# A change to a kernel

A Trainium2 kernel in raw Bass. Each change is traced through the code before it is run; then its result is given, and at the end why.

## The inputs

From the reference program:

~~~python
D_MODEL = 1024
BATCH = 1
SEQ = 256
DEPTH = 2
DEC_BATCH = 8
DEC_SEQ = 8
PAST_LEN = 1024
PAGE_SIZE = 128
F32 = jnp.float32
RMS_EPS = 1e-6
CONV_WIDTH = 4
SSD_HEADS = 8
SSD_HEAD_DIM = 64
SSD_INNER = SSD_HEADS * SSD_HEAD_DIM
SSD_GROUPS = 2
SSD_STATE = 64
SSD_CONV_DIM = SSD_INNER + 2 * SSD_GROUPS * SSD_STATE
SSD_CHUNK = 64
HG_HEADS = 4
HG_KEY = 128
HG_VAL = 128
HG_INNER = HG_HEADS * HG_VAL
HG_CHUNK = 16
MLA_HEADS = 8
MLA_Q_LORA = 256
MLA_KV_LORA = 256
MLA_NOPE = 64
MLA_ROPE = 32
MLA_V = 64
MLA_INNER = MLA_HEADS * MLA_V
ROPE_THETA = 10000.0
Q_BLOCK = 128
LRU_WIDTH = 512
LRU_BLOCKS = 8
LRU_BLOCK_DIM = LRU_WIDTH // LRU_BLOCKS
LRU_C = 8.0
N_BRANCH = 4
BRANCH_WIDTH = 512
IN_SIZES = (SSD_INNER, SSD_CONV_DIM, SSD_HEADS,
            HG_HEADS * HG_KEY, HG_HEADS * HG_KEY, HG_INNER, HG_INNER,
            MLA_Q_LORA, MLA_KV_LORA, MLA_ROPE,
            LRU_WIDTH, LRU_WIDTH,
            N_BRANCH * D_MODEL)
D_IN = sum(IN_SIZES)
MOE_GROUPS = 4
~~~

## The kernel

This version passes the check below. Parts that the changes do not touch are left out, as marked.

~~~python
from contextlib import ExitStack
import concourse.bass as bass
import numpy as np
from concourse import mybir
ALU = mybir.AluOpType
ACT = mybir.ActivationFunctionType
AX = mybir.AxisListType
F32 = mybir.dt.float32
I32 = mybir.dt.int32
U32 = mybir.dt.uint32
P = 128
DEPTH, D, SEQ, NB, TS = 2, 1024, 256, 8, 8
NSAMP = NB * TS
T = SEQ + NSAMP
KD = D // P
NREQ = 1 + NB
PAST, PAGE = 1024, 128
NPAGE = PAST // PAGE
EPS = 1e-6
NH, HD, NST = 8, 64, 64
HG_LEVELS = (2, 4, 8, 16, 32, 64, 128, 256)
MH, NOPE, ROPE = 8, 64, 32
ATT_SCALE = float((NOPE + ROPE) ** -0.5)
NEXP, HID = 32, 256
CAP, SLOTS = 64, 4
IN_SLOTS = 5
MAX_PASS = -(-T // CAP)
BIG = 1e30
Z0, XBC0, HQ0, HF0, HI0, HG0, QD0, KVD0, LX0, LY0, GL0 = 0, 4, 10, 14, 18, 22, 26, 28, 30, 34, 38
NPROJ = 70
C_N1, C_N2, C_BMOD, C_CW, C_CB, C_SSDN, C_HG0, C_HG1, C_SEL, C_HGN, C_QN, C_KVN, C_BR, C_BI, C_LA, C_DSK, C_DTB, C_ALOG = (
# ... lines 32 to 35 left out
        self.sem, self.n = sem, 0
    def link(self, eng, ins):
        self.n += 1
        ins.then_inc(self.sem, 1)
        eng.wait_ge(self.sem, self.n)
class Core:
    pass
def prompt(ap):
    return ap[:, :, 0:SEQ]
def sample(ap):
    return ap[:, :, SEQ:T].rearrange("p k (b t) -> p k b t", t=TS)
def mod_product(K, pe, bank, silu_c, panel, first, last):
    for q in range(4):
        mm = pe.matmul(K.ps[32 * q:32 * q + NREQ, bank, :], silu_c, panel[:, q * 512:(q + 1) * 512], start=first, stop=last)
    return mm
def spare_panel(wmod):
    return wmod[:, 2, 0:1024].rearrange("p (n c) -> p n c", n=2)
def mod_rows(K, dst, bank, part):
    for q in range(4):
        ins = K.nc.vector.tensor_copy(dst[32 * q:32 * q + NREQ, part, :], K.ps[32 * q:32 * q + NREQ, bank, :])
# ... lines 56 to 58 left out
        mm = pe.transpose(K.ps[:, bank, m * P:(m + 1) * P], rows[:, part, m * P:(m + 1) * P], K.ident[:, :])
# ... lines 60 to 67 left out
    return K.nc.vector.scalar_tensor_tensor(out=K.gain[:, n], in0=K.mod[:, 24 * n + 8:24 * n + 16, :], scalar=1.0,
                                            in1=K.cols[:, c:c + 8].unsqueeze(2).to_broadcast([P, 8, NREQ]),
                                            op0=ALU.add, op1=ALU.mult)
def load_in_panel(K, sp, l, n, j, win):
    sp.dma_start(win[:, j], K.d["w_in"][l, n].rearrange("o p k n -> p (o k) n")).then_inc(K.sem(f"in_loaded{j}"), 16)
def load_late_mod(K, sp, l, k, wmod):
    for n in range(2):
        sp.dma_start(wmod[:, n], K.d["w_mod"][l, n + 1, k].rearrange("o p n -> p (o n)")).then_inc(K.sem(f"late_loaded{n}"), 16)
# ... lines 76 to 91 stand in the diff
            act.dma_start(K.cols[:, :], K.d["cols"][l]).then_inc(s("cols_loaded"), 16)
            act.wait_ge(s("n1_inv"), 1)
            nc.scalar.activation(rstd[:, :], rstd[:, :], ACT.Sqrt).then_inc(s("n1_rstd"), 1)
        @block.tensor
        def _(pe):
            pe.wait_ge(s("n1_squares"), 1)
# ... lines 98 to 117 stand in the diff
            dve.wait_ge(s("mod_turned"), 1)
            link(mod_add_bias(K, 2, 0))
# ... lines 120 to 126 left out
def sum_over_partitions(K, pe, out, tiles, start=True):
    for n, tile in enumerate(tiles):
        mm = pe.matmul(out, K.ones[:, :], tile, start=(n == 0), stop=(n == len(tiles) - 1))
    return mm
def norm_stage(K, n, tag):
    nc, s = K.nc, K.sem
    with nc.sbuf_tensor(tag + "_rstd_row", [P, T], F32) as rstd, nc.Block(no_gpsimd_drain=True) as block:
        @block.vector
        def _(dve):
# ... lines 136 to 139 left out
            v.reciprocal(rstd[:, :], rstd[:, :]).then_inc(s(tag + "_inv"), 1)
# ... lines 141 to 147 left out
        def _(pe):
            pe.wait_ge(s(tag + "_squares"), 1)
            sum_over_partitions(K, pe, K.ps[:, 0, 0:T], [K.h[:, k, :] for k in range(KD)]).then_inc(s(tag + "_sum"), 1)
        @block.scalar
# ... lines 152 to 182 stand in the diff
                pe.wait_ge(s("silu_k_ready"), k + 1)
# ... lines 184 to 227 stand in the diff
            dve.wait_ge(s("late_turned"), 1)
# ... lines 229 to 301 stand in the diff
    SC = SEQ + P + NSAMP
    with ExitStack() as e:
        sb = lambda n, sh: e.enter_context(nc.sbuf_tensor("t_" + n, sh, F32))
        xT, bT, rT = sb("ssd_xT", [P, 3, 512]), sb("ssd_bT", [P, 3, P]), sb("ssd_rT", [P, 3, 3, NH])
# ... lines 306 to 308 left out
        E, M = sb("ssd_E", [P, 2, SC]), sb("ssd_M", [P, 2, SC])
        h0T = sb("ssd_h0T", [P, NB, 256])
# ... lines 311 to 318 stand in the diff
        def _(sp):
            sp.dma_start(h0T[:, :, :], K.d["ssm_T"][l]).then_inc(s("h0T_loaded"), 16)
            sp.dma_start(h0[:, :, :, :], K.d["ssm_P"][l]).then_inc(s("h0_loaded"), 16)
            sp.wait_ge(s("ssm_out_ready"), 1)
            sp.dma_start(K.d["o_ssm"][l], hout[:, :, :, :]).then_inc(s("ssm_stored"), 16)
            sp.wait_ge(s("ssm_stored"), 16)
# ... lines 325 to 377 left out
        def _(dve):
# ... lines 379 to 416 left out
            def pair_y(q):
# ... lines 418 to 422 left out
                v.tensor_tensor(K.proj[:, Z0 + q, :], K.proj[:, Z0 + q, :], zs[:, q, :], ALU.mult).then_inc(s("ssd_pair"), 1)
            dve.wait_ge(s("ssd_zs"), 1)
            for h in range(NH):
# ... lines 426 to 428 left out
                for r, (s0, n, t0, m, c0) in enumerate(REG):
                    ins = v.tensor_scalar(E[0:n, h % 2, c0:c0 + m], K.ps[0:n, h % 2, t0:t0 + m], rT[0:n, r, 0, h:h + 1],
                                          0.0, ALU.subtract, ALU.min)
# ... lines 432 to 435 left out
                    pair_y(h // 2 - 1)
# ... lines 437 to 443 stand in the diff
            for q in range(4):
                end = ep[:, q, :].rearrange("p (b t) -> p b t", t=TS)[:, :, TS - 1:TS].to_broadcast([P, NB, NST])
                link(v.tensor_tensor(hout[:, q, 1:NREQ, :], h0[:, q], end, ALU.mult))
                dve.wait_ge(s("ssd_state"), q + 1)
                v.tensor_tensor(hout[:, q, 1:NREQ, :], hout[:, q, 1:NREQ, :],
# ... lines 449 to 474 stand in the diff
        pe.wait_ge(s("ssd_pair"), q - 1)
    pe.wait_ge(s("ssd_M"), h + 1)
    for r, (s0, n, t0, m, c0) in enumerate(REG):
# ... lines 478 to 529 stand in the diff
    with (nc.sbuf_tensor("u_hg_D", [P, 2, 4, T], F32) as Dk, nc.sbuf_tensor("hg_mask", [P, len(HG_LEVELS) - 1, T], I32) as mask,
          nc.Block(no_gpsimd_drain=True) as block):
        q = K.proj[:, HQ0:HQ0 + 4, :]
        NL = len(HG_LEVELS)
        @block.sync
        def _(sp):
            sp.dma_start(mask[:, :, :], K.d["k_mask"]).then_inc(s("hg_mask_loaded"), 16)
# ... lines 537 to 548 left out
        def _(dve):
            v, link = nc.vector, lambda ins: K.vc.link(dve, ins)
            link(v.memset(G.A[:, :, SEQ:T], 0.0))
            def decays(n):
                L = HG_LEVELS[n]
# ... lines 554 to 588 left out
        def _(act):
            for n, L in enumerate(HG_LEVELS):
                act.wait_ge(s("hg_seg"), n + 1)
                w = Dk[:, n % 2, :, 0:width(L)]
                nc.scalar.activation(w, w, ACT.Exp).then_inc(s("hg_D"), 1)
        @block.tensor
        def _(pe):
# ... lines 596 to 599 left out
            for n, L in enumerate(HG_LEVELS):
# ... lines 601 to 603 left out
                W = Dk[:, n % 2]
# ... lines 605 to 616 left out
        sb = lambda n, sh: e.enter_context(nc.sbuf_tensor("t_" + n, sh, F32))
# ... lines 618 to 621 left out
        be, rstd = sb("hg_be", [P, 4, NB]), sb("hg_rstd", [P, 4, T])
        block = e.enter_context(nc.Block(no_gpsimd_drain=True))
# ... lines 624 to 722 left out
LN_FLOOR = 1e-18
LOG_LN_FLOOR = -41.44653167389282
# ... lines 725 to 727 left out
        sb = lambda n, sh: e.enter_context(nc.sbuf_tensor("t_" + n, sh, F32))
        wuq, wuk = sb("w_uq", [P, 2, 768]), sb("w_uk", [NOPE, MH, 256])
        sq, rstd = sb("mla_sq", [P, 4, T]), sb("mla_rstd", [P, 2, T])
        qn, rot = sb("mla_qn", [NOPE, 2, T]), sb("mla_rot", [ROPE, 2, T])
        block = e.enter_context(nc.Block(no_gpsimd_drain=True))
# ... lines 733 to 777 left out
        def _(act):
            act.wait_ge(s("mla_inv"), 1)
            nc.scalar.activation(rstd[:, :, :], rstd[:, :, :], ACT.Sqrt).then_inc(s("mla_rstd"), 1)
# ... lines 781 to 821 left out
        def _(sp):
            for g in range(2):
                load_keys(K, sp, l, g, page_numbers(K, sp, 0, g), A.keys)
# ... lines 825 to 889 left out
        def _(act):
            for n in range(2):
                act.wait_ge(s("pr_arg"), n + 1)
                w = p[:, :, 0:(n + 1) * P]
                nc.scalar.activation(w, w, ACT.Exp, scale=ATT_SCALE).then_inc(s("pr_exp"), 1)
                load_values(K, act, l, n, page_numbers(K, act, 0, n), A.values)
# ... lines 896 to 912 left out
        sb = lambda n, sh: e.enter_context(nc.sbuf_tensor("t_" + n, sh, F32))
# ... lines 914 to 919 left out
        block = e.enter_context(nc.Block(no_gpsimd_drain=True))
        rows = lambda r: slice(r * NSAMP, (r + 1) * NSAMP)
        @block.sync
        def _(sp):
            for n in range(1, PAIRS):
                for g in range(2):
                    pages = page_numbers(K, sp, n, g)
                    sp.wait_ge(s("keys_used"), 2 * n - 1 + g)
                    load_keys(K, sp, l, g, pages, A.keys)
# ... lines 929 to 1029 left out
        def _(sp):
            sp.dma_start(wuv[:, :, :, :], K.d["w_uv"][l]).then_inc(s("uv_loaded"), 16)
        @block.tensor
        def _(pe):
            pe.wait_ge(s("uv_loaded"), 16)
            for h in range(MH):
                for k in range(2):
                    mm = pe.matmul(K.ps[64 * (h % 2):64 * (h % 2) + 64, h // 2, 0:T], wuv[:, k, h, :], A.qa[:, k, h, :],
                                   start=(k == 0), stop=(k == 1))
            mm.then_inc(s("yc_done"), 1)
        @block.vector
        def _(dve):
            dve.wait_ge(s("yc_done"), 1)
            nc.vector.tensor_copy(K.proj[:, HF0:HF0 + 4, :], K.ps[:, 0:4, 0:T])
def lru_stage(K, l):
    nc, s = K.nc, K.sem
    with ExitStack() as e:
        sb = lambda n, sh: e.enter_context(nc.sbuf_tensor("t_" + n, sh, F32))
# ... lines 1048 to 1050 left out
        block = e.enter_context(nc.Block(no_gpsimd_drain=True))
        X, Y = K.proj[:, LX0:LX0 + 4, :], K.proj[:, LY0:LY0 + 4, :]
        @block.sync
        def _(sp):
            sp.dma_start(w[:, :, :, :], K.d["lru_w"][l]).then_inc(s("lru_w_loaded"), 16)
            sp.dma_start(h0[:, :, :], K.d["lru_state"][l]).then_inc(s("lru_h0_loaded"), 16)
            sp.wait_ge(s("lru_out_ready"), 1)
            sp.dma_start(K.d["o_lru"][l], hout[:, :, :]).then_inc(s("lru_stored"), 16)
            sp.wait_ge(s("lru_stored"), 16)
        @block.tensor
        def _(pe):
            pe.wait_ge(s("lru_w_loaded"), 16)
            for n in range(2):
                for c in range(4):
                    mm = pe.matmul(K.ps[:, 4 * n + c, 0:T], w[:, n, c, :], X[:, c], start=True, stop=True)
                mm.then_inc(s("lru_gates"), 1)
# ... lines 1067 to 1085 left out
        def _(dve):
# ... lines 1087 to 1110 left out
            v.tensor_copy(hout[:, :, 1:NREQ], sample(X)[:, :, :, TS - 1]).then_inc(s("lru_out_ready"), 1)
            dve.wait_ge(s("lru_gelu"), 1)
            v.tensor_tensor(Y, X, Y, ALU.mult)
def merge_stage(K, l):
    nc, s = K.nc, K.sem
    SL = 4
    SRC = (Z0, HQ0, HF0, LY0)
    with (nc.sbuf_tensor("u_wbr", [P, SL, 4, 512], F32) as wb, nc.sbuf_tensor("mg_tmp", [P, 2, T], F32) as tmp,
          nc.Block(no_gpsimd_drain=True) as block):
        @block.sync
        def _(sp):
            for n in range(12):
                if n >= SL:
                    m = n - SL + 1
# ... lines 1125 to 1135 stand in the diff
                pe.wait_ge(s(f"mg_loaded{n % SL}"), 16 * (n // SL + 1))
# ... lines 1137 to 1152 left out
        @block.vector
        def _(dve):
# ... lines 1155 to 1162 stand in the diff
                else:
                    v.tensor_tensor(tmp[:, t % 2], K.ps[:, t % 8, 0:T], K.proj[:, GL0 + t, :], ALU.mult).then_inc(s("mg_read"), 1)
                    dve.wait_ge(s("mg_read"), t + 1)
                    link(v.tensor_tensor(K.h[:, m, :], K.h[:, m, :], tmp[:, t % 2], ALU.add))
            dve.sem_inc(s("mg_merged"), 1)
# ... lines 1168 to 1179 left out
def router_stage(K, l, R):
    nc, s = K.nc, K.sem
    with ExitStack() as e:
        sb = lambda n, sh: e.enter_context(nc.sbuf_tensor("t_" + n, sh, F32))
        w, bias = sb("w_router", [P, KD, 36]), sb("b_router", [1, 36])
# ... lines 1185 to 1188 left out
        block = e.enter_context(nc.Block(no_gpsimd_drain=True))
        REG = ((0, P), (P, P), (SEQ, NSAMP))
        @block.sync
        def _(sp):
            sp.dma_start(w[:, :, :], K.d["w_router"][l]).then_inc(s("rt_w_loaded"), 16)
            sp.dma_start(bias[:, :], K.d["b_router"][l]).then_inc(s("rt_b_loaded"), 16)
# ... lines 1195 to 1219 left out
        def _(dve):
            v, link = nc.vector, lambda ins: K.vc.link(dve, ins)
            def first_max(x, mx, onehot, tmp, n):
                bc = lambda a: a.unsqueeze(2).to_broadcast([P, 3, n])
# ... lines 1224 to 1234 left out
            G, E = L[:, :, 0:4], L[:, :, 4:36].rearrange("p r (g e) -> p r g e", g=4)
# ... lines 1236 to 1295 left out
        sb = lambda n, sh: e_.enter_context(nc.sbuf_tensor("t_" + n, sh, F32))
# ... lines 1297 to 1299 left out
        block = e_.enter_context(nc.Block(no_gpsimd_drain=True))
# ... lines 1301 to 1433 left out
    flat = K.proj[:, :, :].rearrange("p n t -> p (n t)")
# ... lines 1435 to 1467 left out
        def _(pe):
            for r, (t0, n) in enumerate(((0, P), (P, P), (SEQ, NSAMP))):
                pe.wait_ge(s("rows_summed"), r + 1)
                for k in range(KD):
                    mm = pe.transpose(K.ps[:, k, t0:t0 + n], yr[0:n, 0, r, k * P:(k + 1) * P], K.ident[0:n, 0:n])
            mm.then_inc(s("moe_fm"), 1)
def build(nc, d, n_pool):
    K = Core()
    K.nc, K.d, K.n_pool = nc, d, n_pool
    with ExitStack() as ctx:
        def sb(name, shape, dt=F32):
            return ctx.enter_context(nc.sbuf_tensor("s_" + name, shape, dt))
        once = {n: ctx.enter_context(nc.semaphore(n)) for n in ("consts_loaded", "silu_c_ready")}
        K.rows_loaded = [ctx.enter_context(nc.semaphore(f"rows_loaded{r}")) for r in range(3)]
        phase_sems, phase = {}, [ExitStack()]
        def sem(name):
# ... lines 1484 to 1489 left out
                def _(sp):
                    for semaphore in (*phase_sems.values(), *K.rows_loaded):
                        sp.sem_clear(semaphore)
# ... lines 1493 to 1496 left out
        K.sem = sem
        K.ps = ctx.enter_context(nc.psum_tensor("ps", [P, 8, 512], F32))
        K.x, K.h, K.proj = sb("x", [P, KD, T]), sb("h", [P, KD, T]), sb("proj", [P, NPROJ, T])
        K.dt, K.acs, K.wend, K.krope = sb("dt", [NH, T]), sb("acs", [NH, T]), sb("wend", [NH, T]), sb("krope", [ROPE, T])
        K.acol = sb("acol", [NH, 1])
        K.cols, K.mod, K.gain = sb("cols", [P, NCOLS]), sb("mod", [P, 48, NREQ]), sb("gain", [P, 2, 8, NREQ])
        K.silu_c, K.fin, K.table = sb("silu_c", [P, KD, NREQ]), sb("fin", [P, KD]), sb("table", [1, NB * NPAGE], I32)
# ... lines 1504 to 1508 left out
        K.ident, K.ones, K.causal, K.keep = (consts[n] for n in ("ident", "ones", "causal", "keep"))
        K.selhead, K.selpair, K.ownb, K.own = (consts[n] for n in ("selhead", "selpair", "ownb", "own"))
        K.cos, K.sin, K.turn, K.eye = (consts[n] for n in ("cos", "sin", "turn", "eye"))
        K.later, K.iota, K.slot, K.first_slot = (consts[n] for n in ("later", "iota", "slot", "first_slot"))
        with nc.Block(no_gpsimd_drain=True) as block:
            @block.sync
            def _(sp):
                for dst, name in ((K.x, "x"), (K.silu_c, "c"), (K.fin, "fin"), (K.table, "table")):
                    sp.dma_start(whole(dst), d[name]).then_inc(once["consts_loaded"], 16)
                for name, dst in consts.items():
                    sp.dma_start(whole(dst), d["k_" + name]).then_inc(once["consts_loaded"], 16)
                sp.wait_ge(once["consts_loaded"], 16 * (4 + len(consts)))
            @block.scalar
            def _(act):
                act.wait_ge(once["consts_loaded"], 16 * (4 + len(consts)))
                nc.scalar.activation(K.silu_c[:, :, :], K.silu_c[:, :, :], ACT.Silu).then_inc(once["silu_c_ready"], 1)
# ... lines 1525 to 1542 stand in the diff
            with ExitStack() as e:
                A = Core()
                A.qa = e.enter_context(nc.sbuf_tensor("u_mla_qa", [P, 2, MH, T], F32))
                A.ckv = e.enter_context(nc.sbuf_tensor("u_mla_ckv", [P, 3, 256], F32))
                A.qr = K.proj[0:ROPE, HI0:HI0 + MH, :]
# ... lines 1548 to 1559 left out
                def _(sp):
                    for j in range(SLOTS):
                        load_expert(K, sp, l, slice(j, j + 1), j)
# ... lines 1563 to 1578 left out
        with nc.Block(no_gpsimd_drain=True) as block:
            @block.sync
            def _(sp):
                sp.dma_start(d["o_y"], K.h[:, :, :]).then_inc(sem("y_stored"), 16)
                sp.wait_ge(sem("y_stored"), 16)
def whole(t):
    return t[tuple(slice(None) for _ in t.shape)]
def constants():
# ... lines 1587 to 1599 left out
    keep = np.ones((P, T), f)
# ... lines 1601 to 1628 left out
    return dict(ident=np.eye(P, dtype=f), ones=np.ones((P, P), f), causal=causal, selhead=selhead, selpair=selpair,
                keep=keep, ownb=ownb, cos=cos, sin=sin, turn=turn, eye=eye, mask=mask, later=later, own=own, iota=iota, slot=slot,
# ... lines 1631 to 1635 left out
def lay_out(w):
    A = {k: np.asarray(v) for k, v in w.items()}
# ... lines 1638 to 1644 left out
    rows = lambda a: a.reshape(Lr, -1, P).transpose(0, 2, 1)
# ... lines 1646 to 1654 left out
    d["cols"] = np.concatenate([
        rows(A["norm1_g"]), rows(A["norm2_g"]), rows(A["b_mod"]), taps,
        rows(np.concatenate([A["ssd_conv_b"], A["lru_conv_b"]], axis=1)), rows(A["ssd_norm_g"]), hg0, hg1, first,
        rows(A["hg_norm_g"]), rows(A["mla_q_norm_g"]), rows(A["mla_kv_norm_g"]), rows(A["lru_b_r"]), rows(A["lru_b_i"]),
        rows(A["lru_a"]), dsk, head], axis=2)
# ... lines 1660 to 1666 stand in the diff
    S = A["state_ssm"]
# ... lines 1668 to 1709 left out
    return tuple(np.ascontiguousarray(a) for a in res)
# ... lines 1711 to 1723 left out
~~~

## The check

Each version is built for the chip and then run in the instruction-level simulator with its race detector on. The run must end, and the outputs must be finite and agree with the reference within bounds. A version can fail by a data race, a semaphore race, a deadlock, NaN or inf, wrong values, a read of memory that it has not written, or a refusal by the build. The simulator fills memory that was never written with NaN and refuses most reads of bytes that still belong to an earlier tile.

## Change 1, to the kernel above

~~~diff
--- before.py
+++ after.py
@@ -76,16 +76,18 @@
 def first_norm_stage(K, l, win, wmod):
     nc, s = K.nc, K.sem
     rows = spare_panel(wmod)
+    flat = win[:, :, :, :].rearrange("p j k n -> p (j k n)")
+    slots = [wmod[:, 0], wmod[:, 1], flat[:, 0:2048], flat[:, 2048:4096]]
     with nc.sbuf_tensor("n1_rstd_row", [P, T], F32) as rstd, nc.Block(no_gpsimd_drain=True) as block:
         @block.sync
         def _(sp):
             for k in range(KD):
                 if k >= 4:
                     sp.wait_ge(s("mod_used"), k - 3)
-                sp.dma_start(wmod[:, k % 4], K.d["w_mod"][l, 0, k]).then_inc(s(f"mod_loaded{k % 4}"), 16)
+                sp.dma_start(slots[k % 4], K.d["w_mod"][l, 0, k]).then_inc(s(f"mod_loaded{k % 4}"), 16)
+            sp.wait_ge(s("mod_used"), KD)
             for j in range(IN_SLOTS):
                 load_in_panel(K, sp, l, slice(j, j + 1), j, win)
-            sp.wait_ge(s("mod_used"), 6)
             load_late_mod(K, sp, l, slice(0, 1), wmod)
         @block.scalar
         def _(act):
@@ -98,20 +100,19 @@
             sum_over_partitions(K, pe, K.ps[:, 0, 0:T], [K.h[:, k, :] for k in range(KD)]).then_inc(s("n1_sum"), 1)
             for k in range(KD):
                 pe.wait_ge(s(f"mod_loaded{k % 4}"), 16 * (k // 4 + 1))
-                mod_product(K, pe, 1, K.silu_c[:, k, :], wmod[:, k % 4], k == 0, k == KD - 1).then_inc(s("mod_used"), 1)
+                mod_product(K, pe, 1, K.silu_c[:, k, :], slots[k % 4], k == 0, k == KD - 1).then_inc(s("mod_used"), 1)
             pe.wait_ge(s("mod_rows_copied"), 1)
             mod_turn(K, pe, rows, 0, 2).then_inc(s("mod_turned"), 1)
         @block.vector
         def _(dve):
             v, link = nc.vector, lambda ins: K.vc.link(dve, ins)
             v.tensor_tensor(K.h[:, :, :], K.x[:, :, :], K.x[:, :, :], ALU.mult).then_inc(s("n1_squares"), 1)
+            link(v.memset(rows[:, 0, :], 0.0))
             dve.wait_ge(s("n1_sum"), 1)
             link(v.tensor_scalar(rstd[:, :], K.ps[:, 0, 0:T], 1.0 / D, EPS, ALU.mult, ALU.add))
             v.reciprocal(rstd[:, :], rstd[:, :]).then_inc(s("n1_inv"), 1)
             dve.wait_ge(s("n1_rstd"), 1)
             link(v.tensor_tensor(K.h[:, :, :], K.x[:, :, :], rstd[:, :].unsqueeze(1).to_broadcast([P, KD, T]), ALU.mult))
-            dve.wait_ge(s("mod_used"), KD - 1)
-            link(v.memset(rows[:, 0, :], 0.0))
             dve.wait_ge(s("mod_used"), KD)
             mod_rows(K, rows, 1, 0).then_inc(s("mod_rows_copied"), 1)
             dve.wait_ge(s("cols_loaded"), 16)
@@ -152,31 +153,28 @@
         def _(act):
             act.wait_ge(s(tag + "_inv"), 1)
             nc.scalar.activation(rstd[:, :], rstd[:, :], ACT.Sqrt).then_inc(s(tag + "_rstd"), 1)
-def projection_stage(K, l, win, wmod):
+def projection_stage(K, l, G, win, wmod):
     nc, s = K.nc, K.sem
-    SL, PB = IN_SLOTS, 5
+    TRIP, BANKS = 10, 5
+    TRIPS, MIXERS = NPROJ // TRIP, -(-GL0 // TRIP)
     MOD, SMALL = 5, 7
-    rows = spare_panel(wmod)
-    with (nc.sbuf_tensor("u_wsmall", [P, KD, ROPE + NH], F32) as wsm, nc.sbuf_tensor("silu_c_k", [P, NREQ], F32) as silu_k,
-          nc.Block(no_gpsimd_drain=True) as block):
+    rows, wsm = spare_panel(wmod), wmod[:, 2, 0:KD * (ROPE + NH)].rearrange("p (k c) -> p k c", k=KD)
+    dtt = wmod[0:NH, 2, 1024:1024 + 3 * T].rearrange("p (q t) -> p q t", q=3)
+    with (nc.sbuf_tensor("conv_in", [P, 10, NB, 3], F32) as cin, nc.sbuf_tensor("conv_out", [P, 10, NREQ, 3], F32) as cout,
+          nc.sbuf_tensor("work", [P, 12 * T], F32) as work, nc.sbuf_tensor("hg_lb", [P, 4, 4], F32) as lb,
+          nc.sbuf_tensor("silu_c_k", [P, NREQ], F32) as silu_k, nc.Block(no_gpsimd_drain=True) as block):
+        xx = work[:, 0:10 * CONV_X].rearrange("p (c x) -> p c x", c=10)
+        t = work[:, :].rearrange("p (n h t) -> p n h t", n=3, h=4)
         @block.sync
         def _(sp):
-            with sp.Fori(1, 7) as i:
-                for j in range(SL):
-                    sp.wait_ge(s("in_evacuated"), (i - 1) * 2 * SL + 2 * j + 2)
-                    load_in_panel(K, sp, l, bass.ds(i * SL + j, 1), j, win)
+            with sp.Fori(1, TRIPS) as i:
+                for m in range(TRIP):
+                    sp.wait_ge(s("in_evacuated"), i * TRIP + m - IN_SLOTS + 1)
+                    load_in_panel(K, sp, l, bass.ds(i * TRIP + m, 1), m % IN_SLOTS, win)
                 sp.wait_ge(s("late_used"), i)
                 load_late_mod(K, sp, l, bass.ds(i, 1), wmod)
             sp.wait_ge(s("late_used"), KD - 1)
             load_late_mod(K, sp, l, slice(KD - 1, KD), wmod)
-        @block.scalar
-        def _(act):
-            act.dma_start(wsm[:, :, :], K.d["w_small"][l]).then_inc(s("small_loaded"), 16)
-            nc.scalar.copy(silu_k[:, :], K.silu_c[:, 0, :]).then_inc(s("silu_k_ready"), 1)
-            with act.Fori(1, KD) as k:
-                act.wait_ge(s("late_used"), k)
-                nc.scalar.copy(silu_k[:, :], K.silu_c[:, bass.ds(k, 1), :].rearrange("p o r -> p (o r)")
-                               ).then_inc(s("silu_k_ready"), 1)
         @block.tensor
         def _(pe):
             def late_mod(k, first, last):
@@ -184,44 +182,49 @@
                 for n in range(2):
                     mm = mod_product(K, pe, MOD + n, silu_k[:, :], wmod[:, n], first, last)
                 mm.then_inc(s("late_used"), 1)
-            for i0, i1 in ((0, 1), (1, 7)):
+            for i0, i1 in ((0, 1), (1, MIXERS), (MIXERS, TRIPS)):
+                if i0 == MIXERS:
+                    pe.wait_ge(s("small_loaded"), 16)
+                    for k in range(KD):
+                        mm = pe.matmul(K.ps[0:ROPE + NH, SMALL, 0:T], wsm[:, k, :], K.h[:, k, :],
+                                       start=(k == 0), stop=(k == KD - 1))
+                    mm.then_inc(s("small_done"), 1)
                 with pe.Fori(i0, i1) as i:
-                    for t in range(2 * SL):
-                        j, m = t // 2, t % 2
-                        if m == 0:
-                            pe.wait_ge(s(f"in_loaded{j}"), i * 16 + 16)
-                        if i0 or t >= PB:
-                            pe.wait_ge(s("in_evacuated"), i * 2 * SL + t - PB + 1)
+                    for m in range(TRIP):
+                        j = m % IN_SLOTS
+                        pe.wait_ge(s(f"in_loaded{j}"), (i * TRIP // IN_SLOTS + m // IN_SLOTS) * 16 + 16)
+                        if i0 or m >= BANKS:
+                            pe.wait_ge(s("in_evacuated"), i * TRIP + m - BANKS + 1)
                         for k in range(KD):
-                            mm = pe.matmul(K.ps[:, t % PB, 0:T], win[:, j, k, m * P:(m + 1) * P], K.h[:, k, :],
+                            mm = pe.matmul(K.ps[:, m % BANKS, 0:T], win[:, j, k, :], K.h[:, k, :],
                                            start=(k == 0), stop=(k == KD - 1))
                         mm.then_inc(s("in_tile_done"), 1)
                     for n in range(2):
                         pe.wait_ge(s(f"late_loaded{n}"), i * 16 + 16)
                     late_mod(i, i0 == 0, False)
-            pe.wait_ge(s("small_loaded"), 16)
-            for k in range(KD):
-                mm = pe.matmul(K.ps[0:ROPE + NH, SMALL, 0:T], wsm[:, k, :], K.h[:, k, :], start=(k == 0), stop=(k == KD - 1))
-            mm.then_inc(s("small_done"), 1)
             for n in range(2):
                 pe.wait_ge(s(f"late_loaded{n}"), 16 * KD)
             late_mod(KD - 1, False, True)
             pe.wait_ge(s("late_rows_copied"), 1)
-            pe.wait_ge(s("in_evacuated"), 14 * SL)
+            pe.wait_ge(s("in_evacuated"), NPROJ)
             mod_turn(K, pe, rows, 0, 0)
             mod_turn(K, pe, rows, 1, 1).then_inc(s("late_turned"), 1)
         @block.vector
         def _(dve):
             v, link = nc.vector, lambda ins: K.vc.link(dve, ins)
-            link(v.memset(rows[:, :, :], 0.0))
-            with dve.Fori(0, 7) as i:
-                for t in range(2 * SL):
-                    dve.wait_ge(s("in_tile_done"), i * 2 * SL + t + 1)
-                    nc.vector.tensor_copy(K.proj[:, bass.ds(i * 2 * SL + t, 1), :], K.ps[:, t % PB:t % PB + 1, 0:T]
-                                          ).then_inc(s("in_evacuated"), 1)
+            with dve.Fori(0, MIXERS) as i:
+                for m in range(TRIP):
+                    dve.wait_ge(s("in_tile_done"), i * TRIP + m + 1)
+                    v.tensor_copy(K.proj[:, bass.ds(i * TRIP + m, 1), :], K.ps[:, m % BANKS:m % BANKS + 1, 0:T]
+                                  ).then_inc(s("in_evacuated"), 1)
             dve.wait_ge(s("small_done"), 1)
             v.tensor_copy(K.krope[:, :], K.ps[0:ROPE, SMALL, 0:T])
-            v.tensor_copy(K.dt[:, :], K.ps[ROPE:ROPE + NH, SMALL, 0:T])
+            v.tensor_copy(K.dt[:, :], K.ps[ROPE:ROPE + NH, SMALL, 0:T]).then_inc(s("dt_copied"), 1)
+            link(v.memset(rows[:, :, :], 0.0))
+            dve.wait_ge(s("in_evacuated"), MIXERS * TRIP)
+            conv_on_vector(K, dve, link, xx, cin, cout)
+            dt_on_vector(K, dve, link, dtt)
+            hgrn_gates_on_vector(K, dve, link, G, t, lb)
             dve.wait_ge(s("late_used"), KD)
             mod_rows(K, rows, MOD, 0)
             mod_rows(K, rows, MOD + 1, 1).then_inc(s("late_rows_copied"), 1)
@@ -229,73 +232,130 @@
             mod_add_bias(K, 0, 1)
             link(mod_add_bias(K, 1, 2))
             norm_gain(K, 1, C_N2)
-def conv_stage(K, l):
-    nc, s = K.nc, K.sem
-    W3, SEG = 3, TS + 3
-    XL = W3 + SEQ + NB * SEG
-    YL = XL - W3
-    S0 = W3 + SEQ
-    with (nc.sbuf_tensor("u_xx", [P, 10, XL], F32) as xx, nc.sbuf_tensor("conv_y", [P, 10, YL + 3], F32) as y,
-          nc.sbuf_tensor("u_conv_in", [P, 10, NB, W3], F32) as cin, nc.sbuf_tensor("conv_out", [P, 10, NREQ, W3], F32) as cout,
-          nc.sbuf_tensor("u_dt_tmp", [NH, 4, T], F32) as dtt,
-          nc.Block(no_gpsimd_drain=True) as block):
-        seg = xx[:, :, S0:XL].rearrange("p c (b t) -> p c b t", t=SEG)
-        segy = y[:, :, S0:YL + 3].rearrange("p c (b t) -> p c b t", t=SEG)
-        @block.sync
-        def _(sp):
-            sp.dma_start(cin[:, :, :, :], K.d["conv_state"][l]).then_inc(s("conv_in_loaded"), 16)
-            sp.wait_ge(s("conv_out_ready"), 1)
-            sp.dma_start(K.d["o_conv"][l], cout[:, :, :, :]).then_inc(s("conv_stored"), 16)
-            sp.wait_ge(s("conv_stored"), 16)
-        @block.vector
-        def _(dve):
-            v, link = nc.vector, lambda ins: K.vc.link(dve, ins)
-            v.memset(xx[:, :, 0:W3], 0.0)
-            for c0, n, p0 in ((0, 6, XBC0), (6, 4, LX0)):
-                v.tensor_copy(xx[:, c0:c0 + n, W3:S0], prompt(K.proj)[:, p0:p0 + n, :])
-                for b in range(NB):
-                    v.tensor_copy(xx[:, c0:c0 + n, S0 + b * SEG + W3:S0 + (b + 1) * SEG],
-                                  K.proj[:, p0:p0 + n, SEQ + b * TS:SEQ + (b + 1) * TS])
-            dve.wait_ge(s("conv_in_loaded"), 16)
-            link(v.tensor_copy(seg[:, :, :, 0:W3], cin[:, :, :, :]))
-            v.tensor_copy(cout[:, :, 0, :], xx[:, :, SEQ:S0])
-            v.tensor_copy(cout[:, :, 1:NREQ, :], seg[:, :, :, TS:SEG]).then_inc(s("conv_out_ready"), 1)
-            for w in range(4):
-                for c in range(10):
-                    tap = K.cols[:, C_CW + 4 * c + w:C_CW + 4 * c + w + 1]
-                    if w == 0:
-                        ins = v.tensor_scalar(y[:, c, 0:YL], xx[:, c, 0:YL], tap, K.cols[:, C_CB + c:C_CB + c + 1],
-                                              ALU.mult, ALU.add)
-                    else:
-                        ins = v.scalar_tensor_tensor(out=y[:, c, 0:YL], in0=xx[:, c, w:w + YL], scalar=tap,
-                                                     in1=y[:, c, 0:YL], op0=ALU.mult, op1=ALU.add)
-                link(ins)
-            v.tensor_copy(prompt(K.proj)[:, LX0:LX0 + 4, :], y[:, 6:10, 0:SEQ])
-            v.tensor_copy(sample(K.proj)[:, LX0:LX0 + 4], segy[:, 6:10, :, 0:TS]).then_inc(s("conv_done"), 1)
-            dve.wait_ge(s("dt_ready"), 1)
-            link(v.scalar_tensor_tensor(out=K.dt[:, :], in0=dtt[:, 0, :], scalar=0.0, in1=dtt[:, 2, :],
-                                        op0=ALU.max, op1=ALU.add))
-            link(v.tensor_scalar(dtt[:, 3, :], K.dt[:, :], K.acol[:, 0:1], -1.0, ALU.mult, ALU.mult))
-            link(v.tensor_tensor_scan(K.acs[:, :], K.keep[0:NH, :], dtt[:, 3, :], 0.0, ALU.mult, ALU.add))
-            v.tensor_tensor(dtt[:, 0, 0:SEQ], K.acs[:, SEQ - 1:SEQ].to_broadcast([NH, SEQ]), K.acs[:, 0:SEQ], ALU.subtract)
-            ac = K.acs[:, SEQ:T].rearrange("p (b t) -> p b t", t=TS)
-            v.tensor_tensor(dtt[:, 0, SEQ:T].rearrange("p (b t) -> p b t", t=TS),
-                            ac[:, :, TS - 1:TS].to_broadcast([NH, NB, TS]), ac, ALU.subtract).then_inc(s("wend_arg"), 1)
-            dve.wait_ge(s("wend_exp"), 1)
-            v.tensor_tensor(K.wend[:, :], dtt[:, 1, :], K.dt[:, :], ALU.mult)
         @block.scalar
         def _(act):
             a, link = nc.scalar, lambda ins: K.ac.link(act, ins)
-            link(a.activation(dtt[:, 0, :], K.dt[:, :], ACT.Identity, bias=K.cols[0:NH, C_DTB:C_DTB + 1]))
-            link(a.activation(dtt[:, 1, :], dtt[:, 0, :], ACT.Abs))
-            link(a.activation(K.acol[:, :], K.cols[0:NH, C_ALOG:C_ALOG + 1], ACT.Exp))
-            link(a.activation(dtt[:, 1, :], dtt[:, 1, :], ACT.Exp, scale=-1.0))
-            a.activation(dtt[:, 2, :], dtt[:, 1, :], ACT.Ln, bias=1.0).then_inc(s("dt_ready"), 1)
+            act.dma_start(wsm[:, :, :], K.d["w_small"][l]).then_inc(s("small_loaded"), 16)
+            act.dma_start(cin[:, :, :, :], K.d["conv_state"][l]).then_inc(s("conv_in_loaded"), 16)
+            def silu_c(k):
+                a.copy(silu_k[:, :], K.silu_c[:, k, :]).then_inc(s("silu_k_ready"), 1)
+            def gate_tiles(i):
+                for m in range(TRIP):
+                    act.wait_ge(s("in_tile_done"), i * TRIP + m + 1)
+                    a.activation(K.proj[:, bass.ds(i * TRIP + m, 1), :], K.ps[:, m % BANKS:m % BANKS + 1, 0:T], ACT.Sigmoid
+                                 ).then_inc(s("in_evacuated"), 1)
+                next_silu_c(i + 1)
+            def next_silu_c(k):
+                act.wait_ge(s("late_used"), k)
+                a.copy(silu_k[:, :], K.silu_c[:, bass.ds(k, 1), :].rearrange("p o r -> p (o r)")
+                       ).then_inc(s("silu_k_ready"), 1)
+            silu_c(0)
+            with act.Fori(1, MIXERS + 1) as k:
+                next_silu_c(k)
+            act.wait_ge(s("in_evacuated"), MIXERS * TRIP)
+            with act.Fori(MIXERS, MIXERS + 1) as i:
+                gate_tiles(i)
+            dt_on_scalar(K, act, link, dtt)
+            act.wait_ge(s("conv_done"), 1)
+            XBC = K.proj[:, XBC0:XBC0 + 6, :]
+            a.activation(XBC, XBC, ACT.Silu)
+            act.dma_start(K.d["o_conv"][l], cout[:, :, :, :]).then_inc(s("conv_stored"), 16)
             act.wait_ge(s("wend_arg"), 1)
             a.activation(dtt[:, 1, :], dtt[:, 0, :], ACT.Exp).then_inc(s("wend_exp"), 1)
-            act.wait_ge(s("conv_done"), 1)
-            a.activation(prompt(K.proj)[:, XBC0:XBC0 + 6, :], y[:, 0:6, 0:SEQ], ACT.Silu)
-            a.activation(sample(K.proj)[:, XBC0:XBC0 + 6], segy[:, 0:6, :, 0:TS], ACT.Silu)
+            hgrn_gates_on_scalar(K, act, link, G, t, lb)
+            with act.Fori(MIXERS + 1, TRIPS) as i:
+                gate_tiles(i)
+            early = K.proj[:, GL0:MIXERS * TRIP, :]
+            a.activation(early, early, ACT.Sigmoid)
+            act.wait_ge(s("conv_stored"), 16)
+TAPS = 4
+SEG = TS + TAPS - 1
+CONV_S0 = TAPS - 1 + SEQ
+CONV_X = CONV_S0 + NB * SEG
+def conv_on_vector(K, dve, link, xx, cin, cout):
+    v, s, W = K.nc.vector, K.sem, TAPS - 1
+    seg = xx[:, :, CONV_S0:CONV_X].rearrange("p c (b t) -> p c b t", t=SEG)
+    v.memset(xx[:, :, 0:W], 0.0)
+    for c0, n, p0 in ((0, 6, XBC0), (6, 4, LX0)):
+        v.tensor_copy(xx[:, c0:c0 + n, W:CONV_S0], prompt(K.proj)[:, p0:p0 + n, :])
+        for b in range(NB):
+            v.tensor_copy(xx[:, c0:c0 + n, CONV_S0 + b * SEG + W:CONV_S0 + (b + 1) * SEG],
+                          K.proj[:, p0:p0 + n, SEQ + b * TS:SEQ + (b + 1) * TS])
+    dve.wait_ge(s("conv_in_loaded"), 16)
+    link(v.tensor_copy(seg[:, :, :, 0:W], cin[:, :, :, :]))
+    v.tensor_copy(cout[:, :, 0, :], xx[:, :, SEQ:CONV_S0])
+    v.tensor_copy(cout[:, :, 1:NREQ, :], seg[:, :, :, TS:SEG])
+    for w in range(TAPS):
+        for c in range(10):
+            tile = XBC0 + c if c < 6 else LX0 + c - 6
+            tap = K.cols[:, C_CW + 4 * c + w:C_CW + 4 * c + w + 1]
+            for y, x in ((K.proj[:, tile, 0:SEQ], xx[:, c, w:w + SEQ]),
+                         (K.proj[:, tile, SEQ:T].rearrange("p (b t) -> p b t", t=TS), seg[:, c, :, w:w + TS])):
+                if w == 0:
+                    ins = v.tensor_scalar(y, x, tap, K.cols[:, C_CB + c:C_CB + c + 1], ALU.mult, ALU.add)
+                else:
+                    ins = v.scalar_tensor_tensor(out=y, in0=x, scalar=tap, in1=y, op0=ALU.mult, op1=ALU.add)
+        link(ins)
+    dve.sem_inc(s("conv_done"), 1)
+def dt_on_scalar(K, act, link, dtt):
+    a, s = K.nc.scalar, K.sem
+    act.wait_ge(s("dt_copied"), 1)
+    link(a.activation(dtt[:, 0, :], K.dt[:, :], ACT.Identity, bias=K.cols[0:NH, C_DTB:C_DTB + 1]))
+    link(a.activation(dtt[:, 1, :], dtt[:, 0, :], ACT.Abs))
+    link(a.activation(K.acol[:, :], K.cols[0:NH, C_ALOG:C_ALOG + 1], ACT.Exp))
+    link(a.activation(dtt[:, 1, :], dtt[:, 1, :], ACT.Exp, scale=-1.0))
+    a.activation(dtt[:, 2, :], dtt[:, 1, :], ACT.Ln, bias=1.0).then_inc(s("dt_ready"), 1)
+def dt_on_vector(K, dve, link, dtt):
+    v, s = K.nc.vector, K.sem
+    dve.wait_ge(s("dt_ready"), 1)
+    link(v.scalar_tensor_tensor(out=K.dt[:, :], in0=dtt[:, 0, :], scalar=0.0, in1=dtt[:, 2, :], op0=ALU.max, op1=ALU.add))
+    link(v.tensor_scalar(dtt[:, 2, :], K.dt[:, :], K.acol[:, 0:1], -1.0, ALU.mult, ALU.mult))
+    link(v.tensor_tensor_scan(K.acs[:, :], K.keep[0:NH, :], dtt[:, 2, :], 0.0, ALU.mult, ALU.add))
+    v.tensor_tensor(dtt[:, 0, 0:SEQ], K.acs[:, SEQ - 1:SEQ].to_broadcast([NH, SEQ]), K.acs[:, 0:SEQ], ALU.subtract)
+    ac = K.acs[:, SEQ:T].rearrange("p (b t) -> p b t", t=TS)
+    v.tensor_tensor(dtt[:, 0, SEQ:T].rearrange("p (b t) -> p b t", t=TS),
+                    ac[:, :, TS - 1:TS].to_broadcast([NH, NB, TS]), ac, ALU.subtract).then_inc(s("wend_arg"), 1)
+    dve.wait_ge(s("wend_exp"), 1)
+    v.tensor_tensor(K.wend[:, :], dtt[:, 1, :], K.dt[:, :], ALU.mult)
+def hgrn_gates_on_scalar(K, act, link, G, t, lb):
+    a, s, x = K.nc.scalar, K.sem, K.proj[:, HF0:HF0 + 4, :]
+    act.wait_ge(s("lb_diff"), 1)
+    a.activation(lb[:, 3, :], lb[:, 3, :], ACT.Sigmoid).then_inc(s("lb_sig"), 1)
+    a.activation(G.k[:, :, :], x, ACT.Sigmoid, scale=-1.0).then_inc(s("hg_sig"), 1)
+    link(a.activation(t[:, 0], x, ACT.Abs))
+    a.activation(t[:, 0], t[:, 0], ACT.Exp, scale=-1.0).then_inc(s("hg_eabs"), 1)
+    act.wait_ge(s("hg_arg"), 1)
+    a.activation(t[:, 1], t[:, 1], ACT.Exp)
+    a.activation(t[:, 2], t[:, 2], ACT.Exp).then_inc(s("hg_e"), 1)
+    act.wait_ge(s("hg_numer"), 1)
+    a.activation(t[:, 1], t[:, 1], ACT.Ln).then_inc(s("hg_ln"), 1)
+    act.wait_ge(s("hg_eabs"), 1)
+    a.activation(t[:, 0], t[:, 0], ACT.Ln, bias=1.0).then_inc(s("hg_ln"), 1)
+def hgrn_gates_on_vector(K, dve, link, G, t, lb):
+    v, s, x = K.nc.vector, K.sem, K.proj[:, HF0:HF0 + 4, :]
+    bc = lambda c: c.unsqueeze(2).to_broadcast([P, 4, T])
+    v.tensor_tensor(lb[:, 3, :], K.cols[:, C_HG1:C_HG1 + 4], K.cols[:, C_HG0:C_HG0 + 4], ALU.subtract
+                    ).then_inc(s("lb_diff"), 1)
+    v.tensor_scalar(t[:, 1], x, 0.0, None, ALU.min)
+    v.tensor_scalar(t[:, 2], x, 0.0, -1.0, ALU.max, ALU.mult).then_inc(s("hg_arg"), 1)
+    dve.wait_ge(s("lb_sig"), 1)
+    link(v.tensor_scalar(lb[:, 0, :], lb[:, 3, :], K.cols[:, C_SEL:C_SEL + 1], None, ALU.mult))
+    v.tensor_scalar(lb[:, 1, :], lb[:, 0, :], -1.0, 1.0, ALU.mult, ALU.add)
+    link(v.tensor_scalar(lb[:, 2, :], lb[:, 0, :], 0.0, None, ALU.is_equal))
+    dve.wait_ge(s("hg_sig"), 1)
+    v.tensor_tensor(G.k[:, :, :], G.k[:, :, :], bc(lb[:, 1, :]), ALU.mult)
+    dve.wait_ge(s("hg_e"), 1)
+    link(v.tensor_tensor(t[:, 2], t[:, 2], bc(lb[:, 0, :]), ALU.mult))
+    link(v.tensor_tensor(t[:, 1], t[:, 1], t[:, 2], ALU.add))
+    v.tensor_scalar(t[:, 1], t[:, 1], LN_FLOOR, None, ALU.max).then_inc(s("hg_numer"), 1)
+    dve.wait_ge(s("hg_numer"), 1)
+    link(v.tensor_scalar(t[:, 2], x, -LOG_LN_FLOOR, 0.0, ALU.add, ALU.min))
+    link(v.tensor_tensor(t[:, 2], t[:, 2], bc(lb[:, 2, :]), ALU.mult))
+    dve.wait_ge(s("hg_ln"), 2)
+    link(v.tensor_tensor(t[:, 1], t[:, 1], t[:, 0], ALU.subtract))
+    link(v.tensor_tensor(t[:, 1], t[:, 1], t[:, 2], ALU.add))
+    for h in range(4):
+        v.tensor_tensor_scan(G.b[:, h, :], K.keep[:, :], t[:, 1, h, :], 0.0, ALU.mult, ALU.add)
 def ssd_stage(K, l):
     nc, s = K.nc, K.sem
     REG = ((0, P, 0, SEQ, 0), (P, P, P, P, SEQ), (SEQ, NSAMP, SEQ, NSAMP, SEQ + P))
@@ -311,8 +371,8 @@
         h0 = sb("ssd_h0", [P, 4, NB, NST])
         hout = sb("ssd_hout", [P, 4, NREQ, NST])
         ep = sb("ssd_ep", [P, 4, NSAMP])
-        zs, yi = sb("ssd_zs", [P, 4, T]), sb("ssd_yi", [P, 4, NSAMP])
-        rstd = sb("ssd_rstd", [P, T])
+        zs, rstd = K.h[:, 0:4, :], K.h[:, 4, :]
+        yi = K.h[:, 5, 0:4 * NSAMP].rearrange("p (q t) -> p q t", q=4)
         block = e.enter_context(nc.Block(no_gpsimd_drain=True))
         XB, BB, CB = K.proj[:, XBC0:XBC0 + 4], K.proj[:, XBC0 + 4], K.proj[:, XBC0 + 5]
         @block.sync
@@ -437,7 +497,7 @@
             decayed(NH - 1)
             pair_y(3)
             dve.wait_ge(s("ssd_pair"), 4)
-            v.tensor_tensor(zs[:, :, :], K.proj[:, Z0:Z0 + 4, :], K.proj[:, Z0:Z0 + 4, :], ALU.mult).then_inc(s("ssd_sq"), 1)
+            v.tensor_tensor(zs, K.proj[:, Z0:Z0 + 4, :], K.proj[:, Z0:Z0 + 4, :], ALU.mult).then_inc(s("ssd_sq"), 1)
             dve.wait_ge(s("h0_loaded"), 16)
             dve.wait_ge(s("ssd_state_p"), 1)
             link(v.tensor_copy(hout[:, :, 0, :], K.ps[:, 4, 0:4 * NST].rearrange("p (q n) -> p q n", q=4)))
@@ -449,26 +509,26 @@
                                 K.ps[:, 5 + q % 2, :].rearrange("p (b n) -> p b n", b=NB), ALU.add
                                 ).then_inc(s("ssd_state_used"), 1)
             dve.wait_ge(s("ssd_ss"), 1)
-            link(v.tensor_scalar(rstd[:, :], K.ps[:, 7, 0:T], 1.0 / 512, EPS, ALU.mult, ALU.add))
-            v.reciprocal(rstd[:, :], rstd[:, :]).then_inc(s("ssd_inv"), 1)
+            link(v.tensor_scalar(rstd, K.ps[:, 7, 0:T], 1.0 / 512, EPS, ALU.mult, ALU.add))
+            v.reciprocal(rstd, rstd).then_inc(s("ssd_inv"), 1)
             dve.wait_ge(s("ssd_rstd"), 1)
             for q in range(4):
                 v.scalar_tensor_tensor(out=K.proj[:, Z0 + q, :], in0=K.proj[:, Z0 + q, :],
-                                       scalar=K.cols[:, C_SSDN + q:C_SSDN + q + 1], in1=rstd[:, :],
+                                       scalar=K.cols[:, C_SSDN + q:C_SSDN + q + 1], in1=rstd,
                                        op0=ALU.mult, op1=ALU.mult)
             dve.wait_ge(s("ssd_state_used"), 4)
             dve.sem_inc(s("ssm_out_ready"), 1)
         @block.scalar
         def _(act):
             a = nc.scalar
-            a.activation(zs[:, :, :], K.proj[:, Z0:Z0 + 4, :], ACT.Silu).then_inc(s("ssd_zs"), 1)
+            a.activation(zs, K.proj[:, Z0:Z0 + 4, :], ACT.Silu).then_inc(s("ssd_zs"), 1)
             act.wait_ge(s("ssd_acspair"), 1)
             a.activation(ep[:, :, :].rearrange("p q t -> p (q t)"), K.ps[:, 7, 0:4 * NSAMP], ACT.Exp).then_inc(s("ssd_ep"), 1)
             for h in range(NH):
                 act.wait_ge(s("ssd_seg"), h + 1)
                 a.activation(E[:, h % 2, :], E[:, h % 2, :], ACT.Exp).then_inc(s("ssd_E"), 1)
             act.wait_ge(s("ssd_inv"), 1)
-            a.activation(rstd[:, :], rstd[:, :], ACT.Sqrt).then_inc(s("ssd_rstd"), 1)
+            a.activation(rstd, rstd, ACT.Sqrt).then_inc(s("ssd_rstd"), 1)
 def ssd_y(K, pe, h, REG, xdt, M):
     q, s = h // 2, K.sem
     if h % 2 == 0 and q >= 2:
@@ -478,52 +538,6 @@
         mm = pe.matmul(K.ps[64 * (h % 2):64 * (h % 2) + 64, 2 + q % 2, t0:t0 + m], xdt[0:n, r, h * HD:(h + 1) * HD],
                        M[0:n, h % 2, c0:c0 + m], start=(r != 1), stop=(r != 0))
     mm.then_inc(s("ssd_y"), 1)
-def hgrn_gates_stage(K, l, G):
-    nc, s = K.nc, K.sem
-    with (nc.sbuf_tensor("u_hg_t", [P, 3, 4, T], F32) as t, nc.sbuf_tensor("hg_lb", [P, 4, 4], F32) as lb,
-          nc.Block(no_gpsimd_drain=True) as block):
-        x = K.proj[:, HF0:HF0 + 4, :]
-        @block.scalar
-        def _(act):
-            a, link = nc.scalar, lambda ins: K.ac.link(act, ins)
-            act.wait_ge(s("lb_diff"), 1)
-            a.activation(lb[:, 3, :], lb[:, 3, :], ACT.Sigmoid).then_inc(s("lb_sig"), 1)
-            a.activation(G.k[:, :, :], x, ACT.Sigmoid, scale=-1.0).then_inc(s("hg_sig"), 1)
-            link(a.activation(t[:, 0], x, ACT.Abs))
-            a.activation(t[:, 0], t[:, 0], ACT.Exp, scale=-1.0).then_inc(s("hg_eabs"), 1)
-            act.wait_ge(s("hg_arg"), 1)
-            a.activation(t[:, 1], t[:, 1], ACT.Exp)
-            a.activation(t[:, 2], t[:, 2], ACT.Exp).then_inc(s("hg_e"), 1)
-            act.wait_ge(s("hg_numer"), 1)
-            a.activation(t[:, 1], t[:, 1], ACT.Ln).then_inc(s("hg_ln"), 1)
-            act.wait_ge(s("hg_eabs"), 1)
-            a.activation(t[:, 0], t[:, 0], ACT.Ln, bias=1.0).then_inc(s("hg_ln"), 1)
-        @block.vector
-        def _(dve):
-            v, link = nc.vector, lambda ins: K.vc.link(dve, ins)
-            bc = lambda c: c.unsqueeze(2).to_broadcast([P, 4, T])
-            v.tensor_tensor(lb[:, 3, :], K.cols[:, C_HG1:C_HG1 + 4], K.cols[:, C_HG0:C_HG0 + 4], ALU.subtract
-                            ).then_inc(s("lb_diff"), 1)
-            v.tensor_scalar(t[:, 1], x, 0.0, None, ALU.min)
-            v.tensor_scalar(t[:, 2], x, 0.0, -1.0, ALU.max, ALU.mult).then_inc(s("hg_arg"), 1)
-            dve.wait_ge(s("lb_sig"), 1)
-            link(v.tensor_scalar(lb[:, 0, :], lb[:, 3, :], K.cols[:, C_SEL:C_SEL + 1], None, ALU.mult))
-            v.tensor_scalar(lb[:, 1, :], lb[:, 0, :], -1.0, 1.0, ALU.mult, ALU.add)
-            link(v.tensor_scalar(lb[:, 2, :], lb[:, 0, :], 0.0, None, ALU.is_equal))
-            dve.wait_ge(s("hg_sig"), 1)
-            v.tensor_tensor(G.k[:, :, :], G.k[:, :, :], bc(lb[:, 1, :]), ALU.mult)
-            dve.wait_ge(s("hg_e"), 1)
-            link(v.tensor_tensor(t[:, 2], t[:, 2], bc(lb[:, 0, :]), ALU.mult))
-            link(v.tensor_tensor(t[:, 1], t[:, 1], t[:, 2], ALU.add))
-            v.tensor_scalar(t[:, 1], t[:, 1], LN_FLOOR, None, ALU.max).then_inc(s("hg_numer"), 1)
-            dve.wait_ge(s("hg_numer"), 1)
-            link(v.tensor_scalar(t[:, 2], x, -LOG_LN_FLOOR, 0.0, ALU.add, ALU.min))
-            link(v.tensor_tensor(t[:, 2], t[:, 2], bc(lb[:, 2, :]), ALU.mult))
-            dve.wait_ge(s("hg_ln"), 2)
-            link(v.tensor_tensor(t[:, 1], t[:, 1], t[:, 0], ALU.subtract))
-            link(v.tensor_tensor(t[:, 1], t[:, 1], t[:, 2], ALU.add))
-            for h in range(4):
-                v.tensor_tensor_scan(G.b[:, h, :], K.keep[:, :], t[:, 1, h, :], 0.0, ALU.mult, ALU.add)
 def hgrn_scores_stage(K, l, G):
     nc, s = K.nc, K.sem
     TILES = ((0, P), (P, P), (SEQ, NSAMP))
@@ -1125,11 +1139,6 @@
                     sp.wait_ge(s("mg_tile"), 4 * min(m, 8) + 2 * max(m - 8, 0))
                 src = K.d["w_branch"][l, n] if n < 8 else K.d["w_out"][l, n - 8]
                 sp.dma_start(wb[:, n % SL].rearrange("p a b -> p (a b)"), src).then_inc(s(f"mg_loaded{n % SL}"), 16)
-        @block.scalar
-        def _(act):
-            for n in range(4):
-                g = K.proj[:, GL0 + 8 * n:GL0 + 8 * n + 8, :]
-                nc.scalar.activation(g, g, ACT.Sigmoid).then_inc(s("mg_gates"), 1)
         @block.tensor
         def _(pe):
             for n in range(12):
@@ -1155,8 +1164,6 @@
             v, link = nc.vector, lambda ins: K.vc.link(dve, ins)
             for t in range(32):
                 n, m = t // 8, t % 8
-                if m == 0:
-                    dve.wait_ge(s("mg_gates"), n + 1)
                 dve.wait_ge(s("mg_tile"), t + 1)
                 if n == 0:
                     v.tensor_tensor(K.h[:, m, :], K.ps[:, t % 8, 0:T], K.proj[:, GL0 + t, :], ALU.mult).then_inc(s("mg_read"), 1)
@@ -1525,18 +1532,17 @@
                 act.wait_ge(once["silu_c_ready"], 1)
         with nc.Fori(0, DEPTH) as l:
             K.vc, K.ac = Chain(sem("dve_step")), Chain(sem("act_step"))
-            with (nc.sbuf_tensor("w_in_panels", [P, IN_SLOTS, KD, 256], F32) as win,
-                  nc.sbuf_tensor("w_mod_panels", [P, 4, 2048], F32) as wmod):
-                first_norm_stage(K, l, win, wmod)
-                projection_stage(K, l, win, wmod)
-            conv_stage(K, l)
-            ssd_stage(K, l)
             with ExitStack() as e:
                 G = Core()
-                G.b, G.k, G.A = (e.enter_context(nc.sbuf_tensor(n, [P, 4, T], F32)) for n in ("hg_b", "hg_k", "hg_A"))
+                G.b, G.k = (e.enter_context(nc.sbuf_tensor(n, [P, 4, T], F32)) for n in ("hg_b", "hg_k"))
+                with (nc.sbuf_tensor("w_in_tiles", [P, IN_SLOTS, KD, P], F32) as win,
+                      nc.sbuf_tensor("w_mod_panels", [P, 3, 2048], F32) as wmod):
+                    first_norm_stage(K, l, win, wmod)
+                    projection_stage(K, l, G, win, wmod)
+                ssd_stage(K, l)
+                G.A = e.enter_context(nc.sbuf_tensor("hg_A", [P, 4, T], F32))
                 G.A01 = e.enter_context(nc.sbuf_tensor("u_hg_A01", [P, 4, P], F32))
                 G.eye = K.eye
-                hgrn_gates_stage(K, l, G)
                 hgrn_scores_stage(K, l, G)
                 hgrn_output_stage(K, l, G)
             end_phase()
@@ -1660,7 +1666,7 @@
     panels = lambda a, n: a.reshape(Lr, a.shape[1] // P, P, a.shape[2] // n, n).transpose(0, 3, 2, 1, 4)
     d["w_mod"] = A["w_mod"].reshape(Lr, KD, P, 3, 2048).transpose(0, 3, 1, 2, 4)
     W = A["w_in"]
-    d["w_in"] = panels(np.concatenate([W[:, :, 0:1280], W[:, :, 1288:3848], W[:, :, 3880:]], axis=2), 256)
+    d["w_in"] = panels(np.concatenate([W[:, :, 0:1280], W[:, :, 1288:3848], W[:, :, 3880:]], axis=2), P)
     d["w_small"] = np.concatenate([W[:, :, 3848:3880], W[:, :, 1280:1288]], axis=2).reshape(Lr, KD, P, 40).transpose(0, 2, 1, 3)
     st = np.concatenate([A["state_ssm_conv"], A["state_lru_conv"]], axis=3)
     d["conv_state"] = st.reshape(Lr, NB, 3, 10, P).transpose(0, 4, 3, 1, 2)
~~~

### Trace

1. The hunks, in order.
- `first_norm_stage`, SP: `slots` become `wmod[:, 0]`, `wmod[:, 1]` and two 2048-wide views of `win`; the `win` loads wait for `mod_used` 8.
- Same stage, PE and DVE: products read `slots[k % 4]`; the memset of `rows[:, 0, :]` moves up.
- `projection_stage`: 70 tiles, `TRIP` 10, banks 0–4, `TRIPS` 7, `MIXERS` = ceil(38/10) = 4; `wsm` and `dtt` lie in `wmod[:, 2]`; `xx` and `t` both view `work`.
- PE: the bank 7 product moves before trip 4.
- DVE evacuates tiles 0–39, clears `rows`, runs conv, dt and gates.
- `conv_stage` goes; ACT evacuates tiles 40–69 with Sigmoid; helper functions are added.
- `ssd_stage`: `zs`, `rstd`, `yi` move into `K.h`, three hunks.
- `hgrn_gates_stage` goes; `mg_gates` and its wait go.
- `build`: `win` [P,5,8,128], `wmod` [P,3,2048], `G.A` allocated later; `w_in` panels 128 wide.

2. First stage. `flat` holds 5·8·128 = 5120 values, so 0:4096 fits. Slot k%4 reloads at `mod_used` k−3, after product k−4. `sp.wait_ge(s("mod_used"), KD)` precedes the `win` loads and `load_late_mod`. `rows` is `wmod[:, 2, 0:1024]`, no longer a slot, and its memset is linked before `mod_rows`. Clean.

3. Tile counts. SP, i=1, m=0: waits `in_evacuated` 6, loads tile 10 into slot 0, last holding tile 5; correct. Tiles 0–4 come from the first stage. SP's loop is `Fori(1, TRIPS)`, so its first load is tile 10. Who loads tiles 5–9? `load_in_panel` appears only in `for j in range(IN_SLOTS)` (tiles 0–4) and in this loop (tiles 10–69). The "correct" above therefore fails: tile 5 is never loaded.

4. Running trip 0 by hand. PE waits `in_loaded{j}` ≥ `(i * TRIP // IN_SLOTS + m // IN_SLOTS) * 16 + 16`. For m=0..4 that is 16, met by the first-stage loads. For m=5, j=0, it is 32. `in_loaded0` stands at 16.
- The next increment of `in_loaded0` is SP's load at i=1, m=0, behind `in_evacuated` ≥ 10+0−5+1 = 6.
- `in_evacuated` rises once per DVE copy, behind `in_tile_done` ≥ m+1. PE finishes tiles 0–4, so `in_tile_done` = 5 and `in_evacuated` = 5.
- The sixth copy needs `in_tile_done` 6, which needs PE's m=5 product, which needs `in_loaded0` 32.
- ACT increments `in_evacuated` only after `act.wait_ge(s("in_evacuated"), MIXERS * TRIP)`, and is held earlier at `late_used` 1, which PE raises only at the end of trip 0.

The cycle is SP → DVE → PE → SP, on every schedule. The totals agree: PE's last wait, i=6, m=9, is (12+1)·16+16 = 224, fourteen loads per slot, while the code issues 1 + 6·2 = 13, reaching 208. The passing code had 35 panels, 5 + 6·5, with none skipped. The run hangs at tile 5 of layer 0.

5. Can a refusal by the build come first? Space per partition, persistent: `x` and `h` 10240 each, `proj` 70·1280 = 89600. Old peak here: `win` 40960 + `wmod` 32768 + `wsm` 1280 = 75008. New: `G.b` and `G.k` 10240, `win` 20480, `wmod` 24576, `work` 15360, `cin` 960, `cout` 1080, `lb` 64 = 72760. It shrinks by 2248 bytes. `ssd_stage` gains 10240 from `G` and loses 5120 + 1024 + 1280 = 7424, a growth of 2816; the constants and some SSD buffers are left out, so that total cannot be formed.

Shapes: `CONV_X` = 259 + 8·11 = 347, and 3470 ≤ 3840. `dtt` ends at 1024 + 960 = 1984 ≤ 2048. `wsm` is 320 values. `yi` is 256 ≤ 320.

6. New operand forms. ACT writes `K.proj` at a register offset from PSUM banks 0–4, fp32 on both sides; ScalarE may read PSUM. `i * TRIP // IN_SLOTS` is a floor division on a loop register; whether the builder accepts it is not printed, and the Trainium skill does not say. The phase holds the semaphores of the moved stages; the `end_phase` lines are partly left out. No printed line shows a refusal.

7. Can a race come before the stall? Up to tile 5, ACT loads `wsm` into `wmod[:, 2, 0:320]`, bytes of `rows[:, 0]`. In the first stage PE's `mod_turn` read those bytes and incremented `mod_turned`, on which DVE waited before that block ended; the DMA belongs to the next block. `cin` is written by one DMA, which also belongs to the next block. PE writes banks 0–4 once each, and DVE reads each behind `in_tile_done`. `silu_c(0)` writes `silu_k`, unread until `late_mod`. Nothing unordered occurs before the stall.

8. The places beyond the stall, briefly.
- `wsm` against `link(v.memset(rows[:, :, :], 0.0))`: `dve.wait_ge(s("small_done"), 1)` stands before it.
- `in_evacuated` has two producers; ACT starts only at 40, after DVE's last increment.
- `xx` against `t`: the last tap is linked before `conv_done`, and ACT's `Abs` into `t[:, 0]` follows `act.wait_ge(s("conv_done"), 1)`.
- `cout` store: its copies precede linked taps, and the DMA follows `conv_done`.
- `dtt[:, 2]` reuse: the reading `scalar_tensor_tensor` is linked before the overwrite.
- Silu on `XBC` follows `conv_done`; `ssd_stage` reads it in a later block.
- `early` covers tiles 38–39, copied by DVE before count 40; with `gate_tiles` covering 40–69, all 32 gate tiles get one Sigmoid, which replaces `mg_gates`.
- `silu_k_ready`: 1 + 4 + 1 + 2 = 8, matching `late_mod` k = 0..7.
- `late_mod(4)` needs only ACT's first loop; `late_mod(6)` needs `gate_tiles(5)`, behind the gates, whose DVE waits depend on nothing later from PE.
- `K.h` in `ssd_stage`: PE's last read of `K.h` lies in the previous block; the lines using `yi` are left out.

None of these is reached in any case.

9. Weighing. The missing loads of tiles 5–9 leave PE waiting for `in_loaded0` 32, SP for `in_evacuated` 6 and DVE for `in_tile_done` 6; this follows from printed lines and holds on every schedule. A refusal over the register division or SSD space is possible but unsupported by the printed code, and no race precedes the stall. The forecast is a deadlock in trip 0 of `projection_stage`, layer 0.

Verdict before the run: it deadlocks (chance of passing: 2 in 100).

### Result

The version deadlocked.

~~~text
DeadlockException: Deadlock detected!
simulate(): machine quiescent with 5 timeline(s) still parked — deadlock:
  Core 0: ACT waits for PE, PE waits for SP, SP waits for ACT.
  The program has branches, so an instruction said to be still to come may never run.
  Core 0: ACT is stuck at I-7406 (FusedRegOps, just before kernel.py:250): late_used (Sem127) is 0 and must be >= 1. PE I-568 (Matmult, kernel.py:49) would add 1, but comes 53 instructions after I-509, where PE is stuck; 3 more instructions would add to it.
  Core 0: PE is stuck at I-509 (EventSemaphore, just before kernel.py:199): in_loaded0 (Sem112) is 16 and must be >= 32. SP I-163 (DMACopy, kernel.py:72) adds 16 on each pass of its loop, and SP is stuck in that loop at I-7373; 2 more instructions would add to it.
  Core 0: SP is stuck at I-7373 (FusedRegOps, just before kernel.py:72): in_evacuated (Sem126) is 5 and must be >= 6. ACT I-1230 (Activation, kernel.py:245) would add 1, but comes 7 instructions after I-7406, where ACT is stuck; 29 more instructions would add to it.
  Core 0: PL is stuck at I-1422 (EventSemaphore): barrier_Pool_Activation_PE_DVE_SP_gather (Sem96) is 0 and must be >= 4. ACT I-296 (EventSemaphore, just after kernel.py:96) adds 1 on each pass of its loop, and ACT is stuck in that loop at I-7406; 79 more instructions would add to it.
  Core 0: DVE is stuck at I-7399 (FusedRegOps, just before kernel.py:218): in_tile_done (Sem128) is 5 and must be >= 6. PE I-471 (Matmult, kernel.py:199) adds 1 on each pass of its loop, and PE is stuck in that loop at I-509; 29 more instructions would add to it.
~~~

## Trying a fix

Steps 3 and 4 found this fault: tiles 5–9 are never loaded. PE's `in_loaded0` 16 against 32, SP's `in_evacuated` 5 against 6 and DVE's `in_tile_done` 5 against 6 are its cycle; ACT's `late_used` 0 follows from it.

~~~diff
--- before.py
+++ after.py
@@ -168,4 +168,7 @@
         @block.sync
         def _(sp):
+            for m in range(IN_SLOTS, TRIP):
+                sp.wait_ge(s("in_evacuated"), m - IN_SLOTS + 1)
+                load_in_panel(K, sp, l, slice(m, m + 1), m % IN_SLOTS, win)
             with sp.Fori(1, TRIPS) as i:
                 for m in range(TRIP):
~~~

Tiles 5–9 now load behind `in_evacuated` 1 to 5, so each slot is refilled only after its previous tile has been copied out. Each slot gets 1 + 1 + 6·2 = 14 loads, and PE's last wait of 224 is met. No space is added. The risk is a fault that the stall hid: the shared `work`, the gate copies by ACT, or left-out lines of `ssd_stage` that use buffers now in `K.h`. The printed waits order the first two. Chance of passing: 85 in 100.

The patched version passed the check.

The run confirms that the loads of tiles 5–9 were the missing piece and that nothing behind the stall fails the check; the patched version was not run on a chip. The patch cures the fault: the weights arrive, and each load waits only for the slot it refills. It gives up no part of the change. Unrolling trip 0 in SP's loop, without tiles 0–4 and without its `load_late_mod`, would be the same repair.

## Why change 1 failed

The deciding rule comes from the code: every count that an engine waits for must be reachable by increments that do not themselves stand behind that wait. In the passing kernel the preload of five 256-wide panels covered all ten tiles of trip 0, so SP's loop could start at trip 1. A chip would hang too (not run): the Trainium skill, Debugging Trainium Hangs, names unsatisfiable semaphore waits as a cause of hangs.

The trace in hindsight. Steps 3 and 4 decided it, and they hold. One clause of step 8 is false: `late_mod(4)` needs more than ACT's first loop, since PE reaches it only after tiles 45–49, which wait for `in_evacuated` 41–45 from `gate_tiles(4)`. The failing run never got that far, and the patched version passes because ACT gets to `gate_tiles(4)` without needing `late_mod(4)`. The message names the cycle through ACT and the trace through DVE; both engines raise `in_evacuated` and both are stuck. The first run already settled that the build accepts `i * TRIP // IN_SLOTS` and the SSD space, which steps 6 and 5 left open. Step 8 left the `yi` lines unseen; the patched version keeps them and passes, which clears them in the simulator alone.

To carry over. When a change alters the tile width, the slots, the prologue or the trips of a hand-pipelined load ring, list which index each prologue and loop load covers, and compare the loads per slot with the consumer's last semaphore wait. Then check that no load waits for a count that only work behind that load can raise.
